# Rescheduling of the output projection and router phase, the last tile's h2 transposes, and the overflow-routing work over the first expert steps

A Trainium2 kernel in raw Bass, reviewed for correctness before it was run.

## The reference

~~~python
import jax, jax.numpy as jnp
from jax import lax
import numpy as np
D_MODEL = 1024
BATCH = 1
SEQ = 512
DEPTH = 1
DEC_BATCH = 8
DEC_SEQ = 4
PAST_LEN = 4096
PAGE_SIZE = 128
MIX_WIDTH = D_MODEL
POOL_WIDTH = MIX_WIDTH // 2
POOL_WINDOWS = (2, 4, 8, 16)
POOL_GROUPS = len(POOL_WINDOWS)
POOL_GROUP_DIM = POOL_WIDTH // POOL_GROUPS
POOL_BUF = max(POOL_WINDOWS) - 1
SGU_WIDTH = MIX_WIDTH - POOL_WIDTH
SGU_HEADS = 4
SGU_HEAD_DIM = SGU_WIDTH // SGU_HEADS
CHUNK = 128
IN_WIDTH = POOL_WIDTH + 2 * SGU_WIDTH
N_EXPERTS = 32
TOP_K = 4
D_FF = D_MODEL
SWIGLU_LIMIT = 7.0
SWIGLU_ALPHA = 1.702
MOE_BLOCK = 128
PLE_DIM = 256
RMS_EPS = 1e-6
LN_EPS = 1e-5
kernel_name = "hybrid_pool_sgu_moe_decoder_step"
def rmsnorm(x, g):
    xf = x.astype(jnp.float32)
    y = xf * lax.rsqrt(jnp.mean(xf * xf, axis=-1, keepdims=True) + RMS_EPS)
    return (y * g.astype(jnp.float32)).astype(x.dtype)
def head_layernorm(v, g, b):
    vf = v.astype(jnp.float32)
    mu = jnp.mean(vf, axis=-1, keepdims=True)
    var = jnp.mean(jnp.square(vf - mu), axis=-1, keepdims=True)
    y = (vf - mu) * lax.rsqrt(var + LN_EPS) * g.astype(jnp.float32) + b.astype(jnp.float32)
    return y.astype(v.dtype)
def pool_mix(z, prefix, pos0, w_pool, pool_scale):
    B, L, _ = z.shape
    ext = jnp.concatenate([prefix.astype(z.dtype), z], axis=1)
    cs = jnp.cumsum(ext.astype(jnp.float32), axis=1)
    cs = jnp.pad(cs, ((0, 0), (1, 0), (0, 0)))
    pos = pos0 + jnp.arange(L)
    outs = []
    for g, w in enumerate(POOL_WINDOWS):
        cols = slice(g * POOL_GROUP_DIM, (g + 1) * POOL_GROUP_DIM)
        hi = cs[:, POOL_BUF + 1:POOL_BUF + 1 + L, cols]
        lo = cs[:, POOL_BUF + 1 - w:POOL_BUF + 1 - w + L, cols]
        cnt = jnp.minimum(w, pos + 1).astype(jnp.float32)[None, :, None]
        outs.append((hi - lo) / cnt)
    pooled = jnp.stack(outs, axis=2)
    diff = pooled - z.astype(jnp.float32).reshape(B, L, POOL_GROUPS, POOL_GROUP_DIM)
    y = jnp.einsum('blgc,gcd->blgd', diff.astype(z.dtype), w_pool) * pool_scale
    return y.reshape(B, L, POOL_WIDTH), ext[:, -POOL_BUF:]
def sgu_mix(v, w_s, b_s):
    B, L, H, dh = v.shape
    n_chunks = -(-L // CHUNK)
    pad = n_chunks * CHUNK - L
    vp = jnp.pad(v, ((0, 0), (0, pad), (0, 0), (0, 0))).reshape(B, n_chunks, CHUNK, H, dh)
    mask = jnp.tril(jnp.ones((CHUNK, CHUNK), dtype=bool))
    ws = jnp.where(mask[None], w_s, jnp.zeros_like(w_s))
    mixed = jnp.einsum('hij,bcjhd->bcihd', ws, vp) + b_s.T[None, None, :, :, None]
    return mixed.reshape(B, n_chunks * CHUNK, H, dh)[:, :L]
def mixer(h, pool_prefix, pos0, w_in, w_pool, pool_scale, sgu_ln_g, sgu_ln_b, sgu_w, sgu_b, w_out):
    B, L, _ = h.shape
    z = h @ w_in
    z_pool = z[..., :POOL_WIDTH]
    z_uv = jax.nn.gelu(z[..., POOL_WIDTH:], approximate=False)
    u = z_uv[..., :SGU_WIDTH].reshape(B, L, SGU_HEADS, SGU_HEAD_DIM)
    v = z_uv[..., SGU_WIDTH:].reshape(B, L, SGU_HEADS, SGU_HEAD_DIM)
    a_out, pool_buf = pool_mix(z_pool, pool_prefix, pos0, w_pool, pool_scale)
    v = head_layernorm(v, sgu_ln_g, sgu_ln_b)
    b_out = (u * sgu_mix(v, sgu_w, sgu_b)).reshape(B, L, SGU_WIDTH)
    mix = jnp.concatenate([a_out, b_out], axis=-1) @ w_out
    return mix, pool_buf, v.reshape(B, L, SGU_WIDTH)
def moe(h, w_router, b_router, w_up, b_up, w_down, b_down):
    B, L, D = h.shape
    T = B * L
    x = h.reshape(T, D)
    logits = (x @ w_router + b_router).astype(jnp.float32)
    top_logit, top_idx = lax.top_k(logits, TOP_K)
    top_w = jax.nn.softmax(top_logit, axis=-1).astype(x.dtype)
    A = T * TOP_K
    flat_e = top_idx.reshape(-1)
    flat_tok = jnp.arange(A) // TOP_K
    flat_w = top_w.reshape(-1)
    order = jnp.argsort(flat_e)
    sorted_e = flat_e[order]
    counts = jnp.bincount(flat_e, length=N_EXPERTS)
    padded = (counts + MOE_BLOCK - 1) // MOE_BLOCK * MOE_BLOCK
    pad_end = jnp.cumsum(padded)
    pad_start = pad_end - padded
    sort_start = jnp.cumsum(counts) - counts
    dest = pad_start[sorted_e] + (jnp.arange(A) - sort_start[sorted_e])
    n_blocks = -(-A // MOE_BLOCK) + N_EXPERTS
    n_slots = n_blocks * MOE_BLOCK
    slot_tok = jnp.full((n_slots,), T, dtype=jnp.int32).at[dest].set(flat_tok[order].astype(jnp.int32))
    slot_w = jnp.zeros((n_slots,), x.dtype).at[dest].set(flat_w[order])
    block_e = jnp.minimum(jnp.searchsorted(pad_end, jnp.arange(n_blocks) * MOE_BLOCK, side='right'),
                          N_EXPERTS - 1)
    x_pad = jnp.concatenate([x, jnp.zeros((1, D), x.dtype)], axis=0)
    xb = x_pad[slot_tok].reshape(n_blocks, MOE_BLOCK, D)
    def expert_block(args):
        xe, e = args
        gu = xe @ w_up[e] + b_up[e]
        glu = jnp.minimum(gu[:, :D_FF], SWIGLU_LIMIT)
        lin = jnp.clip(gu[:, D_FF:], -SWIGLU_LIMIT, SWIGLU_LIMIT)
        act = glu * jax.nn.sigmoid(SWIGLU_ALPHA * glu) * (lin + 1.0)
        return act @ w_down[e] + b_down[e]
    yb = lax.map(expert_block, (xb, block_e))
    y = jnp.zeros((T + 1, D), x.dtype).at[slot_tok].add(yb.reshape(n_slots, D) * slot_w[:, None])
    return y[:T].reshape(B, L, D)
def layer(x, p, pool_prefix, pos0, norm_mix, w_in, w_pool, pool_scale, sgu_ln_g, sgu_ln_b,
          sgu_w, sgu_b, w_out, norm_ffn, w_router, b_router, w_up, b_up, w_down, b_down,
          w_ple_gate, w_ple_proj):
    mix, pool_buf, v = mixer(rmsnorm(x, norm_mix), pool_prefix, pos0, w_in, w_pool, pool_scale,
                             sgu_ln_g, sgu_ln_b, sgu_w, sgu_b, w_out)
    x = x + mix
    x = x + moe(rmsnorm(x, norm_ffn), w_router, b_router, w_up, b_up, w_down, b_down)
    x = x + jax.nn.sigmoid(x @ w_ple_gate) * (p.astype(x.dtype) @ w_ple_proj)
    return x, pool_buf, v
def setup_inputs(seed: int = 0) -> dict:
    key = jax.random.key(seed)
    ks = jax.random.split(key, 32)
    f32 = jnp.float32
    nrm = lambda k, shape, scale: jax.random.normal(k, shape, f32) * scale
    return {
        "x_prompt": nrm(ks[0], (BATCH, SEQ, D_MODEL), 1.0),
        "x_sample": nrm(ks[1], (DEC_BATCH, DEC_SEQ, D_MODEL), 1.0),
        "state_pool": nrm(ks[2], (DEPTH, DEC_BATCH, POOL_BUF, POOL_WIDTH), 1.0),
        "p_prompt": nrm(ks[3], (DEPTH, BATCH, SEQ, PLE_DIM), 1.0),
        "p_sample": nrm(ks[4], (DEPTH, DEC_BATCH, DEC_SEQ, PLE_DIM), 1.0),
        "norm_mix": 1.0 + nrm(ks[5], (DEPTH, D_MODEL), 0.01),
        "w_in": nrm(ks[6], (DEPTH, D_MODEL, IN_WIDTH), D_MODEL ** -0.5),
        "w_pool": nrm(ks[7], (DEPTH, POOL_GROUPS, POOL_GROUP_DIM, POOL_GROUP_DIM), POOL_GROUP_DIM ** -0.5),
        "pool_scale": 1.0 + nrm(ks[8], (DEPTH, POOL_GROUPS, POOL_GROUP_DIM), 0.1),
        "sgu_ln_g": 1.0 + nrm(ks[9], (DEPTH, SGU_HEADS, SGU_HEAD_DIM), 0.01),
        "sgu_ln_b": nrm(ks[10], (DEPTH, SGU_HEADS, SGU_HEAD_DIM), 0.01),
        "sgu_w": nrm(ks[11], (DEPTH, SGU_HEADS, CHUNK, CHUNK), CHUNK ** -0.5),
        "sgu_b": 1.0 + nrm(ks[12], (DEPTH, SGU_HEADS, CHUNK), 0.1),
        "w_out": nrm(ks[13], (DEPTH, MIX_WIDTH, D_MODEL), MIX_WIDTH ** -0.5),
        "norm_ffn": 1.0 + nrm(ks[14], (DEPTH, D_MODEL), 0.01),
        "w_router": nrm(ks[15], (DEPTH, D_MODEL, N_EXPERTS), D_MODEL ** -0.5),
        "b_router": nrm(ks[16], (DEPTH, N_EXPERTS), 0.01),
        "w_up": nrm(ks[17], (DEPTH, N_EXPERTS, D_MODEL, 2 * D_FF), D_MODEL ** -0.5),
        "b_up": nrm(ks[18], (DEPTH, N_EXPERTS, 2 * D_FF), 0.01),
        "w_down": nrm(ks[19], (DEPTH, N_EXPERTS, D_FF, D_MODEL), D_FF ** -0.5),
        "b_down": nrm(ks[20], (DEPTH, N_EXPERTS, D_MODEL), 0.01),
        "w_ple_gate": nrm(ks[21], (DEPTH, D_MODEL, D_MODEL), D_MODEL ** -0.5),
        "w_ple_proj": nrm(ks[22], (DEPTH, PLE_DIM, D_MODEL), PLE_DIM ** -0.5),
        "norm_final": 1.0 + nrm(ks[23], (D_MODEL,), 0.01),
    }
def reference(x_prompt, x_sample, state_pool, p_prompt, p_sample, norm_mix, w_in, w_pool,
              pool_scale, sgu_ln_g, sgu_ln_b, sgu_w, sgu_b, w_out, norm_ffn, w_router, b_router,
              w_up, b_up, w_down, b_down, w_ple_gate, w_ple_proj, norm_final):
    xp, xs = x_prompt, x_sample
    zero_prefix = jnp.zeros((x_prompt.shape[0], POOL_BUF, POOL_WIDTH), x_prompt.dtype)
    pool_p, pool_s, v_s = [], [], []
    for i in range(DEPTH):
        lw = (norm_mix[i], w_in[i], w_pool[i], pool_scale[i], sgu_ln_g[i], sgu_ln_b[i], sgu_w[i],
              sgu_b[i], w_out[i], norm_ffn[i], w_router[i], b_router[i], w_up[i], b_up[i],
              w_down[i], b_down[i], w_ple_gate[i], w_ple_proj[i])
        xp, bp, _ = layer(xp, p_prompt[i], zero_prefix, 0, *lw)
        xs, bs, vs = layer(xs, p_sample[i], state_pool[i], PAST_LEN, *lw)
        pool_p.append(bp)
        pool_s.append(bs)
        v_s.append(vs)
    y_prompt = rmsnorm(xp, norm_final)
    y_sample = rmsnorm(xs, norm_final)
    new_pool_prompt = jnp.stack(pool_p, axis=0)
    new_pool_sample = jnp.stack(pool_s, axis=0)
    new_sgu_v_sample = jnp.stack(v_s, axis=0)
    return (y_prompt, y_sample, new_pool_prompt, new_pool_sample, new_sgu_v_sample)
_drawn_inputs = setup_inputs
def setup_inputs(seed=0):
    import zlib
    import numpy as np
    out = dict(_drawn_inputs(seed))
    spreads = {}
    factors = {'sgu_ln_g': 19.588,
     'sgu_ln_b': 65.024,
     'b_up': 8.0,
     'b_down': 59.875,
     'norm_final': 194.799,
     'norm_mix': 2.748,
     'norm_ffn': 10.959,
     'b_router': 8.0}
    for name, (base, spread) in spreads.items():
        noise = np.random.default_rng([zlib.crc32(name.encode()), seed]).standard_normal(out[name].shape)
        drawn = base * np.exp(spread * noise) if base else spread * noise
        out[name] = __import__('jax').numpy.asarray(drawn.astype(out[name].dtype))
    for name, factor in factors.items():
        out[name] = (out[name] * factor).astype(out[name].dtype)
    return out
~~~

## The kernel before

This version passed the check below.

Parts that the change does not touch are left out, as marked.

~~~python
from contextlib import ExitStack
import concourse.bass as bass
from concourse import mybir
F32 = mybir.dt.float32
F32R = mybir.dt.float32r
I32 = mybir.dt.int32
U32 = mybir.dt.uint32
ALU = mybir.AluOpType
ACT = mybir.ActivationFunctionType
AX = mybir.AxisListType
P = 128
RING = 6
SPLIT = 3
UP_CHUNKS = 8
DN_CHUNKS = 4
STEP_CHUNKS = UP_CHUNKS + DN_CHUNKS
FIRST_GATHER = 7
NO_ROW = 4096
def build(nc, x_prompt, x_sample, state_pool, p_prompt, p_sample, norm_mix, w_in, w_pool, pool_scale,
          sgu_ln_g, sgu_ln_b, sgu_w, sgu_b, w_out, norm_ffn, w_router, b_router, w_up, b_up, w_down,
          b_down, w_ple_gate, w_ple_proj, norm_final,
          y_prompt, y_sample, new_pool_prompt, new_pool_sample, new_sgu_v):
    SEQ, D = x_prompt.shape[1:]
    DB, DS = x_sample.shape[:2]
    NS = DB * DS
    T = SEQ + NS
    TT = SEQ // P + 1
    LAST = TT - 1
    NT = [P] * LAST + [NS]
    PW = state_pool.shape[3]
    PB = state_pool.shape[2]
    G = PW // P
    LASTG = G - 1
    WINDOWS = (2, 4, 8, 16)
    KD = D // P
    IN = w_in.shape[2]
    SG = (IN - PW) // 2
    E = w_router.shape[2]
    FF = w_down.shape[2]
    TOPK = 4
    PD = w_ple_proj.shape[1]
    KP = PD // P
    OVER = T * TOPK // P - 1
    NBLK = E + OVER + 2
    LEAD = 16
    SB = LEAD + DS
    EXT = LEAD + SEQ + DB * SB
    NORM_EPS, LN_EPS = 1e-6, 1e-5
    LIMIT, ALPHA = 7.0, 1.702
    xn_dram = nc.dram_tensor("xn_rows", [T, D], F32, kind="Internal").ap()
    y4_dram = nc.dram_tensor("expert_rows", [T * TOPK, D], F32, kind="Internal").ap()
# ... lines 52 to 54 left out
    with ctx:
        def sb(name, shape, dt=F32, scope=ctx):
            return scope.enter_context(nc.sbuf_tensor(name, shape, dt))
        def sem(name):
            return ctx.enter_context(nc.semaphore(name))
# ... lines 60 to 260 left out
        HT = T // 2
        assert SEQ > HT
        POOL_STORES = 2 + DB
        YB = 2
        YK = (yk0, yk1)
        ple = [ple0[:], ple1[:]] + [ple_rest[:, t] for t in range(TT - 2)]
        ps = ctx.enter_context(nc.psum_tensor("ps", [P, 8, 512], F32))
        START = [("xT", 0), ("xT", 1), ("v", 0), ("xT", 2), ("v", 1), ("xT", 3), ("v", 2), ("xT", 4), ("misc", 0), ("v", 3),
                 ("blockw", 0), ("v", 4)]
        assert TT == 5
        JOBS = [(name, "A" if name[0] == "v" else "V") for name in START]
# ... lines 272 to 275 left out
        JOB = {name: n for n, (name, _) in enumerate(JOBS)}
        EMPTIED = {}
# ... lines 278 to 347 left out
        s_lused = sem("chunk_lo_used")
        s_mixlo = sem("mix_low_parts")
        s_gated = sem("gated_products")
        s_woh = sem("w_out_high_parts")
        s_wol = sem("w_out_low_parts")
        s_outa = sem("last_tile_half_summed")
        s_pout = sem("pools_stored")
        s_outp = sem("out_summed")
        s_outd = sem("out_added")
        s_h2p = sem("h2_transposed")
        s_h2d = sem("h2T_copied")
        s_lgp = sem("logits_summed")
        s_lgd = sem("logits_scaled")
        s_rkp = sem("ranks_summed")
        s_rkd = sem("ranks_read")
        s_cntp = sem("counts_summed")
        s_cntd = sem("counts_read")
        s_pTp = sem("p_transposed")
        s_pTd = sem("pT_copied")
# ... lines 367 to 433 left out
        TORD = (LAST, *range(LAST))
        BORD = (0, LAST, *range(1, LAST))
        PLE_BANK = {1: 0, 2: 0, 3: 6, 4: 0}
        BD_BANK = (2, 2, 2, 2, 6)
# ... lines 438 to 452 left out
        def _(sp):
# ... lines 454 to 505 left out
            def load_dn(J, s, e, c):
                raw_free(J, s)
                sp.dma_start(raw[:, slot(s), :].rearrange("p (j n) -> p j n", j=2),
                             dn_dram[bass.ds(e * DN_CHUNKS + c, 1), :, :, :].rearrange(
                                 "a p j n -> p (a j) n")).then_inc(ring[s % RING], 16)
            def step(J, e_up, e_dn):
                for c in range(UP_CHUNKS):
                    load_up(J, UP_CHUNKS + c, e_up, c)
# ... lines 514 to 532 left out
            with sp.Fori(0, E - 1) as J:
                step(J, J + 1, J)
            sp.wait_ge(s_route, 1)
            n_over = sp.value_load(over_i[0:1, 0:1], min_val=0, max_val=OVER)
            with sp.If(n_over > 0):
# ... lines 538 to 545 left out
            J = n_over + (E - 1)
# ... lines 547 to 574 left out
        def _(pool):
            chain = [0]
            def link(ins):
                chain[0] += 1
                ins.then_inc(s_pchain, 1)
                pool.wait_ge(s_pchain, chain[0])
            pool.memset(resid[:, LAST, :], 0.0).then_inc(s_resid0, 1)
# ... lines 582 to 628 left out
            for g in range(G):
# ... lines 630 to 635 left out
                for i in range(g + 1):
# ... lines 637 to 642 left out
                    else:
                        ins.then_inc(s_sum, 1)
                    src = dst
            pool.wait_ge(s_job, JOB[("u", G - 1)] + 1)
# ... lines 647 to 659 left out
            def gather(u, col):
                used = u if isinstance(u, int) else pool.to_reg(u)
                pool.wait_ge(s_xzero, 1)
                if not (isinstance(u, int) and u == 0):
                    pool.wait_ge(s_xtp, used)
                for t in range(TT):
                    pool.wait_ge(s_xrow[t], 16)
                pool.indirect_dma_start(x_rows[:], None, xn_dram[:, :], bass.IndirectOffsetOnAxis(ap=col, axis=0),
                                        bounds_check=last_token, oob_is_err=False).then_inc(s_gather, 16)
            def scatter(u):
                ready = u + 1 if isinstance(u, int) else pool.to_reg(u + 1)
                pool.wait_ge(s_route, 1)
                pool.wait_ge(s_stage, ready)
                pool.wait_ge(s_y, ready)
                pool.indirect_dma_start(y4_dram[:, :], bass.IndirectOffsetOnAxis(ap=scatter_col[:, 0:1], axis=0),
                                        y_rows[:], None,
                                        bounds_check=last_row, oob_is_err=False).then_inc(s_scat, 16)
            def step(J):
                pool.wait_ge(s_stage, J if isinstance(J, int) else pool.to_reg(J))
                gather(J + 2, gather_col[:, 0:1])
                scatter(J - 1)
# ... lines 681 to 684 left out
            step(1)
            pool.wait_ge(s_route, 1)
            n_over = pool.value_load(over_i[0:1, 0:1], min_val=0, max_val=OVER)
            with pool.Fori(2, E - 1) as J:
# ... lines 689 to 699 left out
        def _(act):
# ... lines 701 to 708 left out
            def x_high(t):
                job_filled(act, ("xT", t))
                act.activation(xTh[:, :, t * P:t * P + NT[t]],
                               banks(("xT", t)).rearrange("p a (b n) -> p (a b) n", n=P)[:, :, 0:NT[t]],
                               ACT.Copy).then_inc(s_xh, 1)
            def w_v_high(i):
                act.wait_ge(ld[("w_v", "w_v2")[i]], 16)
                act.activation(w_v_hi[:, w_z_halves[i], :], w_v_sb[:, w_z_halves[i], :], ACT.Copy).then_inc(s_wvh, 1)
            def v_out(t):
                job_filled(act, ("v", t))
# ... lines 719 to 734 left out
            for i, ks in enumerate(w_z_halves):
                act.activation(w_z_hi[i][:], w_z_sb[:, ks, :], ACT.Copy).then_inc(s_wzh, 1)
            for t in range(2, TT):
                v_out(t)
            act.wait_ge(ld["w_u"], 32)
            act.activation(w_u_hi[:], w_u_sb[:], ACT.Copy).then_inc(s_wuh, 1)
            act.wait_ge(s_ext0, 2)
            act.wait_ge(s_emptied["V"], EMPTIED[("misc", 0)])
            for g in range(G):
# ... lines 744 to 749 left out
                act.activation(ext[:, g, LEAD + SEQ:].rearrange("p (b s) -> p b s", b=DB)[:, :, LEAD:],
                               new.rearrange("p (b s) -> p b s", b=DB), ACT.Copy).then_inc(s_emptied["A"], 1)
            job_filled(act, ("newpool", 0))
            act.activation(pool_rows[0:PB, :], bank(("newpool", 0))[0:PB, :], ACT.Copy).then_inc(s_achain, 1)
            act.activation(pool_rows_s[0:NS, :], bank(("newpool", 0), 1)[0:NS, :], ACT.Copy).then_inc(s_emptied["A"], 1)
            act.wait_ge(s_achain, 1)
            act.dma_start(new_pool_prompt[0, 0], pool_rows[0:PB, :]).then_inc(s_pout, 16)
# ... lines 757 to 759 left out
            for g in range(G):
                name = ("u", g)
                if g == LASTG:
                    act.wait_ge(ld["w_out"], 16)
                    act.wait_ge(s_pout, 16 * POOL_STORES)
                    act.activation(w_out_hi0[:], w_out_a[:, 0], ACT.Copy).then_inc(s_woh, 1)
                    act.activation(w_out_hi1[:], w_out_a[:, 1], ACT.Copy).then_inc(s_woh, 1)
                job_filled(act, name)
                act.activation(uT[:, g, :].rearrange("p (b n) -> p b n", b=2), banks(name)[:, :, 0:HT],
                               ACT.Gelu).then_inc(s_emptied["A"], 1)
            act.wait_ge(s_v, TT)
            act.dma_start(new_sgu_v.rearrange("a b s c -> (a b s) c"), v_sb[0:NS, LAST, :]).then_inc(s_out, 16)
            act.activation(w_out_hi23[:], w_out_a[:, 2:4], ACT.Copy).then_inc(s_woh, 1)
            act.wait_ge(s_mix, 2 * G)
            act.wait_ge(s_out, 16)
# ... lines 775 to 778 left out
            for i in range(2):
                act.wait_ge(ld[("w_out2", "w_out3")[i]], 16)
                act.activation(w_out_hi_b[:, 2 * i:2 * i + 2], w_out_b[:, 2 * i:2 * i + 2], ACT.Copy).then_inc(s_woh, 1)
            def square2(t):
                act.wait_ge(s_outd, t + 1)
                act.wait_ge(s_sq, TT + t)
                act.activation(junk2[:], resid[:, t, :], ACT.Square, accum_out=sq2[:, t:t + 1]).then_inc(s_sq, 1)
            def bias_high():
                act.wait_ge(ld["bias"], 80)
                act.activation(bias_hl[0:2 * E, 0:2 * FF], bias_raw[0:2 * E, 0:2 * FF], ACT.Copy)
                act.activation(bias_hl[0:3 * E, 2 * FF:], bias_raw[0:3 * E, 2 * FF:], ACT.Copy).then_inc(s_bias_hi, 1)
            def exponentials(t):
                act.wait_ge(s_top, t + 1)
                act.activation(exps[:, t, :], top8[:, t, 0:TOPK], ACT.Exp, bias=neg_max[:, t:t + 1],
                               accum_out=exp_sum[:, t:t + 1]).then_inc(s_exp, 1)
            bias_high()
            for t in range(TT):
                square2(t)
                if t >= 1:
                    act.wait_ge(s_lgp, t)
                act.wait_ge(s_h2p, t + 1)
                act.activation(h2T[:], h2_banks.rearrange("p a (b n) -> p (a b) n", n=P), ACT.Copy).then_inc(s_h2d, 1)
                if t > 0:
                    exponentials(t - 1)
            act.wait_ge(s_sq, 2 * TT)
            act.wait_ge(s_pTp, 1)
            act.activation(pT[:, :, 0:SEQ], ps[:, 0:KP, :], ACT.Copy).then_inc(s_pTd, 1)
            act.wait_ge(s_pTp, 2)
            act.activation(pT[:, :, SEQ:T], ps[:, 3, 0:KP * NS].rearrange("p (k n) -> p k n", n=NS), ACT.Copy).then_inc(s_pTd, 1)
            def hi_part(J, s):
                wait_landed(act, J, s)
                wait_split_used(act, s_hused, J, s)
                if not (isinstance(J, int) and STEP_CHUNKS * J + s < SPLIT):
                    wait_lo(act, J, s - SPLIT)
                act.activation(w_hi[:, s % SPLIT, :], raw[:, slot(s), :], ACT.Copy).then_inc(s_hi, 1)
            exponentials(LAST)
            for t in range(TT):
                act.wait_ge(s_xrow[t], 16)
            act.wait_ge(s_outp, TT)
            act.wait_ge(s_lgp, TT)
            hi_part(0, 0)
            hi_part(0, 1)
            hi_part(0, 2)
            act.wait_ge(s_ple0p, 1)
            act.activation(ple0[:], ple_banks.rearrange("p a n -> p (a n)"), ACT.Copy).then_inc(s_ple0d, 1)
            def xT_high(u):
                act.wait_ge(s_xtp, u + 1)
                act.activation(xT_hi[:].rearrange("p k n -> p (k n)"), tp, ACT.Copy).then_inc(s_xhi, 1)
            def aT_high(u):
                act.wait_ge(s_atp, u + 1)
                act.activation(aT_hi[:].rearrange("p k n -> p (k n)"), tp, ACT.Copy).then_inc(s_ahi, 1)
            def swish(u):
                act.wait_ge(s_glu, u + 1)
                act.activation(glu[:], glu[:], ACT.Gelu_apprx_sigmoid).then_inc(s_gs, 1)
            def y_out(u, chunks):
                act.wait_ge(s_lused, chunks)
                if not (isinstance(u, int) and u == 0):
                    act.wait_ge(s_scat, 16 * u)
                act.activation(y_rows[:], dn, ACT.Copy).then_inc(s_y, 1)
            def step(J, first=False):
                for x in range(STEP_CHUNKS):
                    hi_part(J, UP_CHUNKS + x)
                    if x == 0 and first:
                        swish(0)
                    if x == 1 and first:
                        act.wait_ge(s_gTp, 1)
                        act.activation(gatesT[:], gates_banks.rearrange("p a n -> p (a n)")[:, 0:T], ACT.Copy).then_inc(s_gthi, 1)
                    if x == 2 and not first:
                        y_out(J - 1, STEP_CHUNKS * J + UP_CHUNKS)
# ... lines 848 to 857 left out
            step(1)
            act.wait_ge(s_route, 1)
            n_over = act.value_load(over_i[0:1, 0:1], min_val=0, max_val=OVER)
            with act.Fori(2, E - 1) as J:
# ... lines 862 to 866 left out
            J = n_over + (E - 1)
            def gate_high(c):
                wait_landed(act, J, STEP_CHUNKS + c)
                act.activation(gate_hi[c][:].rearrange("p j n -> p (j n)"), raw[:, slot(c), :], ACT.Copy).then_inc(s_ghi, 1)
            hi_part(J, UP_CHUNKS)
            hi_part(J, UP_CHUNKS + 1)
# ... lines 873 to 879 left out
            def ple_out(t):
# ... lines 881 to 883 left out
                act.activation(ple[t][0:NT[t]], pair(PLE_BANK[t])[0:NT[t]].rearrange("p a n -> p (a n)"),
                               ACT.Copy).then_inc(s_ple, 1)
            gate_high(0)
            gate_high(1)
# ... lines 888 to 894 left out
            def x2_high(i):
# ... lines 896 to 899 left out
                act.activation(x2T_hi[:, i % 2, :, 0:n],
                               x2_bank(i).rearrange("p a (b n) -> p (a b) n", n=P)[:, :, 0:n], ACT.Copy).then_inc(s_x2h, 1)
            def gate_sigmoid(i):
                if i >= 2:
# ... lines 904 to 917 left out
            act.wait_ge(s_gmm, 1)
            act.activation(gate[0:NS, 0, :], gate_bank(0)[NS:2 * NS].rearrange("p a n -> p (a n)"), ACT.Copy).then_inc(s_glow, 1)
            gate_sigmoid(0)
            for i in range(2, TT):
# ... lines 922 to 938 left out
        def _(pe):
# ... lines 940 to 1045 left out
            for g in range(G):
# ... lines 1047 to 1050 left out
                if g == LASTG - 1:
                    gating_products(LASTG)
            pe.wait_ge(ld["router"], 32)
            pe.wait_ge(s_const, 11)
            def out_part(i, ks, part):
# ... lines 1056 to 1058 left out
                if first:
# ... lines 1060 to 1063 left out
                    else:
                        pe.wait_ge(s_outd, i - 1)
                if i == 0:
                    if part == 0:
                        pe.wait_ge(s_woh, w_out_part(ks[-1]))
                        pe.wait_ge(s_mix, (2 * (G - 1) if ks[-1] < LASTG else 2 * G - 1) if ks[-1] < G else 2 * G)
                    elif part == 1:
                        if ks[-1] < G:
# ... lines 1072 to 1082 left out
                            rows_k = ext_hi[:, k, LEAD + i * P:LEAD + i * P + n] if k < G else uT_hi[:, k - G, cols]
                        w = w_out_lo(k) if part == 2 else w_out_hi(k)
                        mm = pe.matmul(out_banks(i)[0:n, b, :], rows_k, w[:, b * 512:(b + 1) * 512], start=(first and k == 0),
                                       stop=(last and k == KD - 1), skip_group_check=True)
                if last:
                    mm.then_inc(s_outp, 1)
                elif i == LAST and part == 2:
                    mm.then_inc(s_outa, 1)
            def h2_transposes(t):
                pe.wait_ge(s_outd, t + 1)
                if t == 0:
                    pe.wait_ge(s_emptied["V"], EMPTIED[("gating", LASTG)])
                else:
                    pe.wait_ge(s_h2d, t)
                for k in range(KD):
                    mm = pe.transpose(h2_banks[:, k // 4, (k % 4) * P:(k % 4 + 1) * P], resid[:, t, k * P:(k + 1) * P], ident[:])
                mm.then_inc(s_h2p, 1)
            def router(t):
                if t == 0:
                    pe.wait_ge(s_emptied["A"], EMPTIED[("u", LASTG)])
                else:
                    pe.wait_ge(s_lgd, t)
                pe.wait_ge(s_h2d, t + 1)
                pe.wait_ge(s_wr, 1)
                for k in range(KD):
                    mm = pe.matmul(logits_bank[:, 0:E], h2T[:, k, :], w_router_sb[:, k, :], start=(k == 0), stop=(k == KD - 1))
                mm.then_inc(s_lgp, 1)
            def ranks(t):
                n = NT[t]
                if t > 0:
# ... lines 1113 to 1118 left out
            def slots(t):
                if t == 0:
                    pe.wait_ge(s_outd, TT)
                pe.wait_ge(s_picks, t + 1)
                for k in range(TOPK):
# ... lines 1124 to 1134 left out
            out_part(1, halves[1], 0)
            h2_transposes(0)
            out_part(1, halves[1], 1)
            router(0)
            out_part(1, halves[1], 2)
            for i in range(2, TT):
                out_part(i, halves[0], 0)
                if i == 2:
                    ranks(0)
                out_part(i, halves[0], 1)
                h2_transposes(i - 1)
                out_part(i, halves[0], 2)
                out_part(i, halves[1], 0)
                router(i - 1)
                out_part(i, halves[1], 1)
                out_part(i, halves[1], 2)
                ranks(i - 1)
            pe.wait_ge(ld["p"], 32)
            pe.wait_ge(s_outd, LAST)
            for t in range(LAST):
                for k in range(KP):
                    mm = pe.transpose(ps[:, k, t * P:(t + 1) * P], p_sb[:, t, k * P:(k + 1) * P], ident[:])
            mm.then_inc(s_pTp, 1)
            h2_transposes(LAST)
            for k in range(KP):
                mm = pe.transpose(ps[:, 3, k * NS:(k + 1) * NS], p_sb[0:NS, LAST, k * P:(k + 1) * P], ident[0:NS, 0:NS])
# ... lines 1161 to 1179 left out
            slots(LAST)
            def gates_transposes():
                pe.wait_ge(s_gates, 1)
                pe.wait_ge(s_ple0d, 1)
                for t in range(TT):
                    mm = pe.transpose(gates_banks[:, t // 4, (t % 4) * P:(t % 4) * P + NT[t]],
                                      gates[0:NT[t], t].rearrange("p g e -> p (g e)"), ident[0:NT[t], 0:NT[t]])
                mm.then_inc(s_gTp, 1)
            def over_slots():
                pe.wait_ge(s_y, 1)
                for k in range(TOPK):
                    pe.wait_ge(s_overpicks, k + 1)
                    for t in range(TT):
                        mm = pe.matmul(over_sum, (over_picks_a, over_picks_b)[k // 2][:, k % 2, t, :], over_rows[:, t, k, :],
                                       start=(k == 0 and t == 0), stop=(k == TOPK - 1 and t == LAST))
                mm.then_inc(s_overps, 1)
            def x_transposes(u):
                pe.wait_ge(s_gather, 16 * u + 16)
                if not (isinstance(u, int) and u <= 1):
# ... lines 1199 to 1204 left out
            def a_transposes(u):
# ... lines 1206 to 1209 left out
                mm.then_inc(s_atp, 1)
            def hi_products(J, s, out, parts, fresh=False, late_low=0):
                wait_hi(pe, J, s)
                for xs in (0, 1):
# ... lines 1214 to 1227 left out
            def up_bias(u, half):
                if half == 0:
                    pe.wait_ge(s_oh, u + 1)
                for c in range(half * FF, (half + 1) * FF, 512):
                    pe.matmul(gu[:, c:c + 512], oh_up[:], bias_hl[:, c:c + 512], start=True, stop=False, skip_group_check=True)
            def up_start(u, late_low=False):
                pe.wait_ge(s_xhi, u + 1)
                if not late_low:
# ... lines 1236 to 1252 left out
            def dn_start(u):
                pe.wait_ge(s_ahi, u + 1)
                pe.wait_ge(s_alo, u + 1)
                if not (isinstance(u, int) and u == 0):
                    pe.wait_ge(s_y, u)
            def step(J, first=False, over=False):
                up_start(J + 1, late_low=first)
                for c in range(UP_CHUNKS):
# ... lines 1261 to 1286 left out
            up_bias(0, 1)
            embedding(ple_banks, 0, bs=(1,)).then_inc(s_ple0p, 1)
            pe.wait_ge(s_cntd, 1)
            x_transposes(0)
            pe.wait_ge(s_xhi, 1)
            for c in range(UP_CHUNKS):
                up_hi(0, c, c, late_low=int(c == 0))
                if c > 0:
                    up_lo(0, c - 1, c - 1)
                if c == UP_CHUNKS - 2:
                    x_transposes(1)
            up_lo(0, UP_CHUNKS - 1, UP_CHUNKS - 1)
            gates_transposes()
            step(0, first=True)
            step(1, over=True)
            pe.wait_ge(s_route, 1)
            n_over = pe.value_load(over_i[0:1, 0:1], min_val=0, max_val=OVER)
            with pe.Fori(2, E - 1) as J:
                step(J)
            with pe.If(n_over > 0):
                with pe.Fori(0, OVER) as b:
                    with pe.If(b < n_over):
                        step(b + (E - 1))
            J = n_over + (E - 1)
            a_transposes(J)
            dn_lo(J, UP_CHUNKS - 1, DN_CHUNKS - 1)
            def b_down_sum(j):
                t = BORD[j]
                if j > 0:
                    pe.wait_ge(s_bd, j if BD_BANK[j] == 2 else j - 1)
                for b in range(2):
                    mm = pe.matmul(pair(BD_BANK[j])[0:NT[t], b, :], gatesT[:, t * P:t * P + NT[t]],
                                   bias_hl[:, 2 * FF + b * 512:2 * FF + (b + 1) * 512], start=True, stop=True)
                mm.then_inc(s_bdp, 1)
            def tail_embedding(t):
                if t > 1:
                    pe.wait_ge(s_ple, t - 1 if t == 2 else t - 2)
                embedding(pair(PLE_BANK[t]), t).then_inc(s_plep, 1)
            tail_embedding(1)
# ... lines 1326 to 1340 left out
            def x2_transposes(i):
# ... lines 1342 to 1351 left out
                mm.then_inc(s_x2tp, 1)
            def gate_products(i, x, rows, b, w, start=False, stop=False):
                for k in range(KD):
                    cols = slice(b * 512, (b + 1) * 512)
# ... lines 1356 to 1389 left out
        def _(dve):
            chain = [0]
            def link(ins):
                chain[0] += 1
                ins.then_inc(s_chain, 1)
                dve.wait_ge(s_chain, chain[0])
            dve.wait_ge(s_ident, 1)
# ... lines 1397 to 1407 left out
            def x_low(t):
                dve.wait_ge(s_xh, t + 1)
                cols = slice(t * P, t * P + NT[t])
                ins = dve.tensor_tensor(xTl[:, :, cols], banks(("xT", t)).rearrange("p a (b n) -> p (a b) n", n=P)[:, :, 0:NT[t]],
                                        xTh[:, :, cols].bitcast(F32), ALU.subtract)
                ins.then_inc(s_emptied["V"], 1)
            def w_v_low(i):
                dve.wait_ge(s_wvh, i + 1)
# ... lines 1416 to 1521 left out
            for h in range(G):
                few = bank(name)[0:NS, h * DS:(h + 1) * DS].rearrange("p (o s) -> p o s", o=1).to_broadcast([NS, DB, DS])
                ins = dve.tensor_tensor(block_w[0:NS, h, :].rearrange("p (b s) -> p b s", b=DB), few, same_seq[0:NS], ALU.mult)
            ins.then_inc(s_emptied["V"], 1)
            dve.wait_ge(s_const, 1 + G)
            link(dve.reciprocal(head_fix[:], head_fix[:]))
# ... lines 1528 to 1552 left out
            def logits_top(t):
                dve.wait_ge(s_lgp, t + 1)
                dve.wait_ge(s_rstd, TT + t + 1)
                dve.scalar_tensor_tensor(out=logits[:, t, :], in0=logits_bank[:, 0:E], scalar=rstd2[:, t:t + 1], in1=b_router_sb[:],
# ... lines 1557 to 1569 left out
                dve.tensor_tensor(chosen_row[:, t], chosen[:, t],
                                  row_code[:, t, :].rearrange("p (k o) -> p k o", o=1).to_broadcast([P, TOPK, E]), ALU.mult)
            def ranks(t):
                dve.wait_ge(s_rkp, t + 1)
                dve.tensor_tensor(route_tmp[:, t], chosen[:, t],
# ... lines 1575 to 1582 left out
            dve.wait_ge(s_const, 11)
            dve.wait_ge(ld["router"], 32)
            dve.tensor_tensor(w_router_sb[:], w_router_sb[:], gain2T[:].rearrange("p (k o) -> p k o", o=1).to_broadcast([P, KD, E]),
                              ALU.mult).then_inc(s_wr, 1)
# ... lines 1587 to 1594 left out
            dve.wait_ge(s_bias_hi, 1)
            dve.wait_ge(s_bzero, 2)
            dve.tensor_tensor(bias_hl[E:2 * E, 0:2 * FF], bias_raw[E:2 * E, 0:2 * FF],
                              bias_hl[E:2 * E, 0:2 * FF].bitcast(F32), ALU.subtract).then_inc(s_bias, 1)
            dve.tensor_tensor(bias_hl[2 * E:3 * E, 2 * FF:], bias_raw[2 * E:3 * E, 2 * FF:],
                              bias_hl[2 * E:3 * E, 2 * FF:].bitcast(F32), ALU.subtract).then_inc(s_bias, 1)
            for i in range(TT):
                if i > 0:
                    logits_top(i - 1)
                dve.wait_ge(s_outp, i + 1)
                for b in range(2):
                    x = resid[0:NT[i], i, b * 512:(b + 1) * 512]
                    ins = dve.tensor_tensor(x, x, out_banks(i)[0:NT[i], b, :], ALU.add)
                ins.then_inc(s_outd, 1)
                if i > 0:
                    ranks(i - 1)
                dve.wait_ge(s_sq, TT + i + 1)
                dve.tensor_scalar(var2[:, i:i + 1], sq2[:, i:i + 1], 1.0 / D, NORM_EPS, ALU.mult, ALU.add).then_inc(s_var, 1)
                dve.wait_ge(s_rstd, TT + i + 1)
                if i >= 1:
                    dve.wait_ge(s_xrow[i - 1], 16)
                dve.scalar_tensor_tensor(out=xn2[:], in0=resid[:, i, :], scalar=rstd2[:, i:i + 1], in1=gain2[:],
                                         op0=ALU.mult, op1=ALU.mult).then_inc(s_xn, 1)
            logits_top(LAST)
            def lo_part(J, s):
                wait_split_used(dve, s_lused, J, s)
                wait_hi(dve, J, s)
# ... lines 1622 to 1629 left out
                                  slot_iota[:].rearrange("p (o n) -> p o n", o=1).to_broadcast([P, TT, P]),
                                  over_pos[:, :, k:k + 1].to_broadcast([P, TT, P]), ALU.is_equal).then_inc(s_overpicks, 1)
            ranks(LAST)
            dve.wait_ge(s_slp, 1)
            dve.tensor_scalar(code_of[:, 0:E], slot_cols, float(NO_ROW), None, ALU.add).then_inc(s_sld, 1)
            dve.wait_ge(s_sld, 1)
            dve.tensor_scalar(token_of[:, 0:E], code_of[:, 0:E], 2, None, ALU.logical_shift_right).then_inc(s_code, 1)
            dve.wait_ge(s_cntp, 1)
            dve.tensor_copy(count[:], count_cols).then_inc(s_cntd, 1)
            lo_part(0, 0)
            dve.wait_ge(s_cntd, 1)
            dve.tensor_scalar(over_depth[:], pos[:], float(2 * P), None, ALU.is_ge)
            link(dve.tensor_scalar(over[:], count[:], float(P + 1), None, ALU.is_ge))
            for m in range(2, TT):
                if m > 2:
                    dve.scalar_tensor_tensor(out=over_depth[:], in0=pos[:], scalar=float(m * P), in1=over_depth[:],
                                             op0=ALU.is_ge, op1=ALU.add)
                link(dve.scalar_tensor_tensor(out=over[:], in0=count[:], scalar=float(m * P + 1), in1=over[:],
                                              op0=ALU.is_ge, op1=ALU.add))
# ... lines 1649 to 1651 left out
            link(dve.tensor_tensor(over_from[:], over_end[:], over[:], ALU.subtract))
            dve.tensor_scalar(over_pos[:], over_pos[:], float(P), None, ALU.subtract)
            dve.memset(gates[:, :, 3, :], 0.0)
            dve.wait_ge(s_exp, TT)
            link(dve.reciprocal(exp_rcp[:], exp_sum[:]))
            link(dve.tensor_tensor(topw[:], exps[:], exp_rcp[:].rearrange("p (t o) -> p t o", o=1).to_broadcast([P, TT, TOPK]),
                                   ALU.mult))
            link(dve.tensor_tensor(route_tmp[:], chosen[:], by_choice(topw[:]).to_broadcast([P, TT, TOPK, E]), ALU.mult))
            dve.tensor_copy(block_expert[:, 0:E], expert_iota[:])
            dve.wait_ge(s_xhi, 1)
            dve.tensor_tensor(xT_lo[:].rearrange("p k n -> p (k n)"), tp, xT_hi[:].rearrange("p k n -> p (k n)").bitcast(F32),
                              ALU.subtract).then_inc(s_xlo, 1)
            LINKS = 1
            moe = {"base": 0, "n": 0}
            def mlink(ins):
                moe["n"] += 1
                ins.then_inc(s_chain, 1)
                dve.wait_ge(s_chain, moe["base"] + moe["n"])
            def stage_scatter(u):
                if not (isinstance(u, int) and u == 0):
# ... lines 1672 to 1699 left out
            def over_routing(x):
# ... lines 1701 to 1716 left out
                if x == 8:
                    mlink(dve.tensor_reduce(block_expert[:, E:], over_cmp, AX.X, ALU.add))
                    dve.tensor_copy(block_expert_i[:], block_expert[:]).then_inc(s_route, 1)
                    dve.wait_ge(s_route, 1)
            def over_codes():
                dve.wait_ge(s_overps, 1)
                mlink(dve.tensor_scalar(code_of[:, E:], over_sum, float(NO_ROW), None, ALU.add))
                dve.tensor_scalar(token_of[:, E:], code_of[:, E:], 2, None, ALU.logical_shift_right).then_inc(s_overd, 1)
                dve.wait_ge(s_overd, 1)
            def step(J, first=False, over=False):
                for x in range(STEP_CHUNKS):
                    if x == 1 and first:
                        activation(0)
                    lo_part(J, UP_CHUNKS + x)
                    if first and x == 2:
                        dve.wait_ge(s_gthi, 1)
                        dve.tensor_tensor(gatesT[E:2 * E, :], gates_banks[E:2 * E].rearrange("p a n -> p (a n)")[:, 0:T],
                                          gatesT[E:2 * E, :].bitcast(F32), ALU.subtract).then_inc(s_gTd, 1)
                    if first:
                        over_routing(x)
                    if over and x < TOPK:
                        over_pick(x)
                    if over and x == 7:
                        over_codes()
                    if x == 4:
                        aT_low(J)
                    if x == 6:
                        stage(J)
# ... lines 1745 to 1751 left out
            for c in range(1, UP_CHUNKS):
                lo_part(0, c)
                if c == 1:
                    mlink(dve.tensor_reduce(gates[:, :, 0, :], route_tmp[:].rearrange("p t k e -> p t e k"), AX.X, ALU.add))
                    for g in range(1, 3):
                        ins = dve.tensor_copy(gates[:, :, g, :], gates[:, :, 0, :])
                    ins.then_inc(s_gates, 1)
                if c == 3:
                    bias_picks(1)
                if c == 5:
                    mlink(dve.tensor_tensor(route_tmp[:], chosen[:],
                                            over_from[:].rearrange("p (o a e) -> p o a e", o=1, a=1).to_broadcast([P, TT, TOPK, E]),
                                            ALU.mult))
            clamps(0, UP_CHUNKS)
            xT_low(1)
            step(0, first=True)
            step(1, over=True)
            before_steps = moe["base"] + moe["n"] - 2 * LINKS
            dve.wait_ge(s_route, 1)
            n_over = dve.value_load(over_i[0:1, 0:1], min_val=0, max_val=OVER)
            with dve.Fori(2, E - 1) as J:
                moe["base"] = J * LINKS + before_steps
                moe["n"] = 0
                step(J)
                assert moe["n"] == LINKS
            with dve.If(n_over > 0):
                with dve.Fori(0, OVER) as b:
                    with dve.If(b < n_over):
                        moe["base"] = (b + (E - 1)) * LINKS + before_steps
                        moe["n"] = 0
                        step(b + (E - 1))
            J = n_over + (E - 1)
# ... lines 1784 to 1806 left out
            tail = [0]
            def tlink(ins):
                tail[0] += 1
                ins.then_inc(s_tchain, 1)
                dve.wait_ge(s_tchain, tail[0])
            def combine(i, ks=range(TOPK)):
# ... lines 1813 to 1816 left out
                for k in ks:
# ... lines 1818 to 1823 left out
                    else:
                        ins.then_inc(s_comb, 1)
            def x2_low(i):
                dve.wait_ge(s_x2h, i + 1)
# ... lines 1828 to 1883 left out
_INS = ["x_prompt", "x_sample", "state_pool", "p_prompt", "p_sample", "norm_mix", "w_in", "w_pool", "pool_scale",
        "sgu_ln_g", "sgu_ln_b", "sgu_w", "sgu_b", "w_out", "norm_ffn", "w_router", "b_router", "w_up", "b_up",
        "w_down", "b_down", "w_ple_gate", "w_ple_proj", "norm_final"]
_OUTS = [(1, 512, 1024), (8, 4, 1024), (1, 1, 15, 512), (1, 8, 15, 512), (1, 8, 4, 512)]
def kernel(**inputs):
# ... lines 1889 to 1894 left out
    for name in _INS:
        a = _np.ascontiguousarray(inputs[name])
        arrays[f"in_{name}_dram"] = a
        args.append(nc.dram_tensor(f"in_{name}_dram", a.shape, _mybir.dt.from_np(a.dtype), kind="ExternalInput").ap())
    for i, shape in enumerate(_OUTS):
        args.append(nc.dram_tensor(f"out_{i}_dram", shape, _mybir.dt.from_np(_np.dtype("float32")), kind="ExternalOutput").ap())
# ... lines 1901 to 1904 left out
~~~

## The change

The change shortens the path from the output projection into the expert loop. The last tile's h2 transposes start once half of its residual is added, and the vector engine copies them out in two halves. On the tensor engine the transposes, router and ranks for tiles 1 to 3 are issued earlier among the projection parts. Overflow routing is spread over expert steps 0 and 1, with its picks and slot sums in step 2, so that the early steps carry less vector work.

~~~diff
--- before.py
+++ after.py
@@ -353,8 +353,10 @@
         s_outa = sem("last_tile_half_summed")
         s_pout = sem("pools_stored")
         s_outp = sem("out_summed")
         s_outd = sem("out_added")
+        s_outh = sem("last_tile_half_added")
+        s_h2h = sem("last_tile_half_transposed")
         s_h2p = sem("h2_transposed")
         s_h2d = sem("h2T_copied")
         s_lgp = sem("logits_summed")
         s_lgd = sem("logits_scaled")
@@ -667,9 +669,8 @@
                 pool.indirect_dma_start(x_rows[:], None, xn_dram[:, :], bass.IndirectOffsetOnAxis(ap=col, axis=0),
                                         bounds_check=last_token, oob_is_err=False).then_inc(s_gather, 16)
             def scatter(u):
                 ready = u + 1 if isinstance(u, int) else pool.to_reg(u + 1)
-                pool.wait_ge(s_route, 1)
                 pool.wait_ge(s_stage, ready)
                 pool.wait_ge(s_y, ready)
                 pool.indirect_dma_start(y4_dram[:, :], bass.IndirectOffsetOnAxis(ap=scatter_col[:, 0:1], axis=0),
                                         y_rows[:], None,
@@ -793,12 +794,13 @@
                                accum_out=exp_sum[:, t:t + 1]).then_inc(s_exp, 1)
             bias_high()
             for t in range(TT):
                 square2(t)
-                if t >= 1:
-                    act.wait_ge(s_lgp, t)
-                act.wait_ge(s_h2p, t + 1)
-                act.activation(h2T[:], h2_banks.rearrange("p a (b n) -> p (a b) n", n=P), ACT.Copy).then_inc(s_h2d, 1)
+                if t < LAST:
+                    if t >= 1:
+                        act.wait_ge(s_lgp, t)
+                    act.wait_ge(s_h2p, t + 1)
+                    act.activation(h2T[:], h2_banks.rearrange("p a (b n) -> p (a b) n", n=P), ACT.Copy).then_inc(s_h2d, 1)
                 if t > 0:
                     exponentials(t - 1)
             act.wait_ge(s_sq, 2 * TT)
             act.wait_ge(s_pTp, 1)
@@ -1088,14 +1090,20 @@
                     mm.then_inc(s_outp, 1)
                 elif i == LAST and part == 2:
                     mm.then_inc(s_outa, 1)
             def h2_transposes(t):
-                pe.wait_ge(s_outd, t + 1)
+                if t < LAST:
+                    pe.wait_ge(s_outd, t + 1)
+                else:
+                    pe.wait_ge(s_outh, 1)
                 if t == 0:
                     pe.wait_ge(s_emptied["V"], EMPTIED[("gating", LASTG)])
                 else:
                     pe.wait_ge(s_h2d, t)
                 for k in range(KD):
+                    if t == LAST and k == KD // 2:
+                        mm.then_inc(s_h2h, 1)
+                        pe.wait_ge(s_outd, TT)
                     mm = pe.transpose(h2_banks[:, k // 4, (k % 4) * P:(k % 4 + 1) * P], resid[:, t, k * P:(k + 1) * P], ident[:])
                 mm.then_inc(s_h2p, 1)
             def router(t):
                 if t == 0:
@@ -1140,16 +1148,16 @@
             for i in range(2, TT):
                 out_part(i, halves[0], 0)
                 if i == 2:
                     ranks(0)
+                h2_transposes(i - 1)
                 out_part(i, halves[0], 1)
-                h2_transposes(i - 1)
                 out_part(i, halves[0], 2)
+                router(i - 1)
                 out_part(i, halves[1], 0)
-                router(i - 1)
                 out_part(i, halves[1], 1)
+                ranks(i - 1)
                 out_part(i, halves[1], 2)
-                ranks(i - 1)
             pe.wait_ge(ld["p"], 32)
             pe.wait_ge(s_outd, LAST)
             for t in range(LAST):
                 for k in range(KP):
@@ -1185,9 +1193,9 @@
                     mm = pe.transpose(gates_banks[:, t // 4, (t % 4) * P:(t % 4) * P + NT[t]],
                                       gates[0:NT[t], t].rearrange("p g e -> p (g e)"), ident[0:NT[t], 0:NT[t]])
                 mm.then_inc(s_gTp, 1)
             def over_slots():
-                pe.wait_ge(s_y, 1)
+                pe.wait_ge(s_y, 2)
                 for k in range(TOPK):
                     pe.wait_ge(s_overpicks, k + 1)
                     for t in range(TT):
                         mm = pe.matmul(over_sum, (over_picks_a, over_picks_b)[k // 2][:, k % 2, t, :], over_rows[:, t, k, :],
@@ -1292,17 +1300,17 @@
             for c in range(UP_CHUNKS):
                 up_hi(0, c, c, late_low=int(c == 0))
                 if c > 0:
                     up_lo(0, c - 1, c - 1)
-                if c == UP_CHUNKS - 2:
-                    x_transposes(1)
             up_lo(0, UP_CHUNKS - 1, UP_CHUNKS - 1)
+            x_transposes(1)
             gates_transposes()
             step(0, first=True)
-            step(1, over=True)
+            step(1)
+            step(2, over=True)
             pe.wait_ge(s_route, 1)
             n_over = pe.value_load(over_i[0:1, 0:1], min_val=0, max_val=OVER)
-            with pe.Fori(2, E - 1) as J:
+            with pe.Fori(3, E - 1) as J:
                 step(J)
             with pe.If(n_over > 0):
                 with pe.Fori(0, OVER) as b:
                     with pe.If(b < n_over):
@@ -1600,15 +1608,24 @@
                               bias_hl[2 * E:3 * E, 2 * FF:].bitcast(F32), ALU.subtract).then_inc(s_bias, 1)
             for i in range(TT):
                 if i > 0:
                     logits_top(i - 1)
+                if i == LAST:
+                    ranks(LAST - 1)
                 dve.wait_ge(s_outp, i + 1)
                 for b in range(2):
                     x = resid[0:NT[i], i, b * 512:(b + 1) * 512]
                     ins = dve.tensor_tensor(x, x, out_banks(i)[0:NT[i], b, :], ALU.add)
+                    if i == LAST and b == 0:
+                        ins.then_inc(s_outh, 1)
                 ins.then_inc(s_outd, 1)
-                if i > 0:
+                if 0 < i < LAST:
                     ranks(i - 1)
+                if i == LAST:
+                    dve.wait_ge(s_h2h, 1)
+                    dve.tensor_copy(h2T[:, 0:KD // 2, :], h2_banks[:, 0, :].rearrange("p (b n) -> p b n", n=P))
+                    dve.wait_ge(s_h2p, TT)
+                    dve.tensor_copy(h2T[:, KD // 2:, :], h2_banks[:, 1, :].rearrange("p (b n) -> p b n", n=P)).then_inc(s_h2d, 1)
                 dve.wait_ge(s_sq, TT + i + 1)
                 dve.tensor_scalar(var2[:, i:i + 1], sq2[:, i:i + 1], 1.0 / D, NORM_EPS, ALU.mult, ALU.add).then_inc(s_var, 1)
                 dve.wait_ge(s_rstd, TT + i + 1)
                 if i >= 1:
@@ -1635,9 +1652,8 @@
             dve.wait_ge(s_sld, 1)
             dve.tensor_scalar(token_of[:, 0:E], code_of[:, 0:E], 2, None, ALU.logical_shift_right).then_inc(s_code, 1)
             dve.wait_ge(s_cntp, 1)
             dve.tensor_copy(count[:], count_cols).then_inc(s_cntd, 1)
-            lo_part(0, 0)
             dve.wait_ge(s_cntd, 1)
             dve.tensor_scalar(over_depth[:], pos[:], float(2 * P), None, ALU.is_ge)
             link(dve.tensor_scalar(over[:], count[:], float(P + 1), None, ALU.is_ge))
             for m in range(2, TT):
@@ -1657,8 +1673,9 @@
             link(dve.tensor_tensor(topw[:], exps[:], exp_rcp[:].rearrange("p (t o) -> p t o", o=1).to_broadcast([P, TT, TOPK]),
                                    ALU.mult))
             link(dve.tensor_tensor(route_tmp[:], chosen[:], by_choice(topw[:]).to_broadcast([P, TT, TOPK, E]), ALU.mult))
             dve.tensor_copy(block_expert[:, 0:E], expert_iota[:])
+            lo_part(0, 0)
             dve.wait_ge(s_xhi, 1)
             dve.tensor_tensor(xT_lo[:].rearrange("p k n -> p (k n)"), tp, xT_hi[:].rearrange("p k n -> p (k n)").bitcast(F32),
                               ALU.subtract).then_inc(s_xlo, 1)
             LINKS = 1
@@ -1722,18 +1739,18 @@
                 dve.wait_ge(s_overps, 1)
                 mlink(dve.tensor_scalar(code_of[:, E:], over_sum, float(NO_ROW), None, ALU.add))
                 dve.tensor_scalar(token_of[:, E:], code_of[:, E:], 2, None, ALU.logical_shift_right).then_inc(s_overd, 1)
                 dve.wait_ge(s_overd, 1)
-            def step(J, first=False, over=False):
+            def step(J, first=False, second=False, over=False):
                 for x in range(STEP_CHUNKS):
                     if x == 1 and first:
                         activation(0)
                     lo_part(J, UP_CHUNKS + x)
                     if first and x == 2:
                         dve.wait_ge(s_gthi, 1)
                         dve.tensor_tensor(gatesT[E:2 * E, :], gates_banks[E:2 * E].rearrange("p a n -> p (a n)")[:, 0:T],
                                           gatesT[E:2 * E, :].bitcast(F32), ALU.subtract).then_inc(s_gTd, 1)
-                    if first:
+                    if first and x < 4 or second and x >= 4:
                         over_routing(x)
                     if over and x < TOPK:
                         over_pick(x)
                     if over and x == 7:
@@ -1764,13 +1781,14 @@
                                             ALU.mult))
             clamps(0, UP_CHUNKS)
             xT_low(1)
             step(0, first=True)
-            step(1, over=True)
-            before_steps = moe["base"] + moe["n"] - 2 * LINKS
+            step(1, second=True)
+            step(2, over=True)
+            before_steps = moe["base"] + moe["n"] - 3 * LINKS
             dve.wait_ge(s_route, 1)
             n_over = dve.value_load(over_i[0:1, 0:1], min_val=0, max_val=OVER)
-            with dve.Fori(2, E - 1) as J:
+            with dve.Fori(3, E - 1) as J:
                 moe["base"] = J * LINKS + before_steps
                 moe["n"] = 0
                 step(J)
                 assert moe["n"] == LINKS
~~~

## The check

The check is the build for the chip, then a run in the instruction-level simulator with its race detector on. The run must end, and the outputs must be finite and agree with the reference within bounds. The ways it can end:

A. it passes
B. a data race: two accesses to the same memory (SBUF, PSUM or DRAM) that nothing orders, a PSUM bank conflict among them
C. a semaphore race: a wait that different increments can meet, or an increment or clear that is not ordered with a wait and can change what the wait sees
D. deadlock or hang: instructions wait on each other for ever, whether the build finds the cycle, the simulator stops, or the run times out
E. NaN or inf turns up in an output or on the way
F. wrong values: finite, but they differ from the reference by more than the check allows
G. a read of memory that was never written or still holds another tile's data, or an access out of bounds
H. the build refuses the kernel: no space, an operand or instruction that the hardware rules do not allow, or a check of the builder such as low-precision accumulation
I. the chip stops the program with an error

## The review, before the run

Ordered by risk. TT=5, LAST=4, E=32.

**Overflow routing moved later.** `over_routing(8)` raises `s_route`, now in DVE step 1 instead of step 0. `stage(1)` at x=6 of that step should wait for scatter(0) through `stage_scatter`, whose body is mostly left out. Keeping `pool.wait_ge(s_route, 1)` in `scatter` would then close a cycle, so removing it is necessary.
- Scatter's visible inputs stay guarded: `scatter_col` by `s_stage`, `y_rows` by `s_y`.
- Pool and ACT wait for `s_route` only after their own step(1). DVE reaches x=8 needing ACT's hi parts, PE's consumption and scatter(0), among others, and none of these needs `s_route`.
- PE and DVE reach `value_load` after step 2, past the increment.

**Overflow slot sums.** `over_slots` runs in step 2 and waits `s_y >= 2`. That is `y_out(1)`, at x==2 of ACT's step 2. It needs `s_lused >= 32` and `s_scat >= 16`; scatter(0) needs only `s_stage` 1 and `s_y` 1 after gather(3). `over_pick` at x 0..3 and `over_codes` at x==7 keep their old relation to PE.

**Chain counts.** `before_steps = base + n - 3*LINKS`, and the loop starts at J=3, so the first base is `base + n`. This is correct. ACT and Pool still loop from 2, with the same absolute semaphore values.

**Last-tile h2 halves.**
- PE waits `s_outh` 1, then transposes k=0..3, which read resid columns 0:512. DVE may still be adding 512:1024, which is disjoint.
- The k=3 transpose raises `s_h2h`. DVE reads `h2_banks[:, 0, :]` while PE writes bank 1 of the pair, so the two use different banks.
- PE waits `s_outd` TT before k=4, so the later write to `ps[:, 3, ...]` is still ordered after the last add.

**h2T reuse.** DVE's write must follow router(3)'s read. `logits_top(3)` waits `s_lgp >= 4` earlier in DVE's program, so it does. Both copies are plain; the second one's `s_h2d` covers the first in order.

**s_h2d has two producers.** ACT makes four increments and DVE the fifth. The fifth follows `s_h2h`, which follows PE's `s_h2d >= 4` wait, so it cannot satisfy that wait. Router(LAST) needs all five.

**Projection loop.** At i, `h2_transposes(i-1)` needs `s_outd >= i` from DVE iteration i-1. That iteration needs router(i-2) and a complete out_part(i-1), both already issued.
- PE `ranks(i-1)` now precedes the part that raises `s_outp`. DVE runs `logits_top(i-1)` before waiting `s_outp`, so there is no cycle.
- At i=LAST, DVE `ranks(3)` waits `s_rkp` 4, and PE `ranks(3)` precedes the final out_part. This closes.
- DVE now blocks on `s_h2h`, which sits behind PE's `ld["p"]` wait. This hangs only if the p load depended on DVE work after this point. That issue code is hidden, but PE already needed p before router(LAST).

**`lo_part(0, 0)` later.** It is still the first lo part. ACT's hi_part(0,3) waits for it, and DVE's intervening `s_exp` comes before ACT's hi parts. There is no cycle.

**`x_transposes(1)` later.** `tp` was freed by `s_xhi` and `s_xlo` of block 0. A hang would need ACT's hidden `xT_high(1)` to precede hi_part(0,7). DVE's matching `xT_low(1)` stands after all lo parts, which suggests ACT's stands after its hi parts too.

**ACT without the copy.** The `pT` copy still follows all out_parts, through `s_pTp` and `s_sq`. A later PE write to `h2_banks` is safe once router(LAST) has waited on `s_h2d`.

**Numerics.** The same values are copied and the summation order within each PSUM group is unchanged.

**Least trusted place.** The split of `over_routing` between steps 0 and 1. Its scratch `over_hits` now lives across `stage(0)` and `activation(1)`, and `over_cmp` (in `route_tmp`) across `stage(1)`. A hidden alias with one of those buffers would be a race or a read of memory that holds another tile's data. Nothing shown indicates one.

Chances: A 0.66, B 0.10, C 0.04, D 0.11, E 0.01, F 0.04, G 0.02, H 0.02, I 0.00.

Forecast: A

## The result

The version passed the check.

## An earlier try

An earlier version of this change deadlocked:

~~~text
DeadlockException: Deadlock detected!
simulate(): machine quiescent with 15 timeline(s) still parked — deadlock:
  core 0 I-1073: parked on SemWait { wait: SyncWait { sync_type: semaphore, id: 165, ant_name: Some("chunk_lo"), wait_mode: sem_ge_imm, wait_value: Some(28), wait_reg: None }, receive_overhead_ns: 8 }
  core 0 I-1076: parked on DeviceAcquire { device: Engine { engine: Activation, component: WAIT_STAGE }, role: OTHER, parts: DeviceParts { mask: 65535, mode: 0 } }
  core 0 I-3067: parked on DeviceAcquire { device: Engine { engine: PE, component: WAIT_STAGE }, role: OTHER, parts: DeviceParts { mask: 65535, mode: 0 } }
  core 0 I-3067: parked on SemWait { wait: SyncWait { sync_type: semaphore, id: 165, ant_name: Some("chunk_lo"), wait_mode: sem_ge_imm, wait_value: Some(28), wait_reg: None }, receive_overhead_ns: 29 }
  core 0 I-3068: parked on DeviceAcquire { device: Engine { engine: PE, component: WAIT_STAGE }, role: OTHER, parts: DeviceParts { mask: 65535, mode: 0 } }
  core 0 I-3069: parked on DeviceAcquire { device: Engine { engine: PE, component: WAIT_STAGE }, role: OTHER, parts: DeviceParts { mask: 65535, mode: 0 } }
[cut]
~~~

From that version to this one:

~~~diff
--- before.py
+++ after.py
@@ -664,19 +664,18 @@
                 pool.wait_ge(s_xzero, 1)
                 if not (isinstance(u, int) and u == 0):
                     pool.wait_ge(s_xtp, used)
                 for t in range(TT):
                     pool.wait_ge(s_xrow[t], 16)
                 pool.indirect_dma_start(x_rows[:], None, xn_dram[:, :], bass.IndirectOffsetOnAxis(ap=col, axis=0),
                                         bounds_check=last_token, oob_is_err=False).then_inc(s_gather, 16)
             def scatter(u):
                 ready = u + 1 if isinstance(u, int) else pool.to_reg(u + 1)
-                pool.wait_ge(s_route, 1)
                 pool.wait_ge(s_stage, ready)
                 pool.wait_ge(s_y, ready)
                 pool.indirect_dma_start(y4_dram[:, :], bass.IndirectOffsetOnAxis(ap=scatter_col[:, 0:1], axis=0),
                                         y_rows[:], None,
                                         bounds_check=last_row, oob_is_err=False).then_inc(s_scat, 16)
             def step(J):
                 pool.wait_ge(s_stage, J if isinstance(J, int) else pool.to_reg(J))
                 gather(J + 2, gather_col[:, 0:1])
                 scatter(J - 1)
~~~

## Which parts matter

Each of these was run through the same check:

- the change without its part at lines 797 to 1098 (from `if t >= 1:`) of the kernel before: deadlocked ("DeadlockException: Deadlock detected! / simulate(): machine quiescent with 31 timeline(s) still parked — deadlock: /   core 0 I-106: parked on SemWait { wait: SyncWait { sync_type: semaphore, id: 133, ant_name: Some("xn_ready"), wait_mode: sem_ge_imm, wait_value: Some(10), wait_reg: None }, receive_overhead_ns: 0 }")
- the change without its part at lines 1296 to 1611 (from `if c == UP_CHUNKS - 2:`) of the kernel before: deadlocked ("DeadlockException: Deadlock detected! / simulate(): machine quiescent with 8 timeline(s) still parked — deadlock: /   core 0 I-113: parked on SemWait { wait: SyncWait { sync_type: semaphore, id: 165, ant_name: Some("chunk_lo"), wait_mode: sem_ge_imm, wait_value: Some(1), wait_reg: None }, receive_overhead_ns: 0 }")

## Why

**Scatter and `s_route`.** In Pool's code, `step(1)` issues `gather(3)` and then `scatter(0)`. In DVE's code, `step(1, second=True)` runs `stage(1)` at x=6 and reaches `over_routing(8)`, which raises `s_route`, at x=8. If `stage(1)` waits for scatter 0, a `pool.wait_ge(s_route, 1)` inside `scatter` makes the two wait on each other. The earlier try kept that wait and deadlocked. It differs from the passing version by that one line, so it decides the point.

The log fits. Block 0 takes lo parts 0 to 7, step 0 takes 8 to 19, and step 1 takes 20 to 31. With one increment per lo part, `chunk_lo` at 28 needs part 27, which is step 1, x=7. So DVE had not finished that part, and `stage(1)` stands just before it. The body of `stage_scatter` is left out and Pool's and DVE's own park lines are cut. The last link, DVE waiting on `s_scat`, is therefore inferred. In the kernel before, x=8 of step 0 raised `s_route` earlier, and the wait was harmless.

**The last tile's h2 halves.** `s_outh`, `s_h2h` and the fifth `s_h2d` tie PE and DVE together, and the parts only work together.
- Without lines 797 to 1098, nothing raises `s_h2h`. DVE stops at `dve.wait_ge(s_h2h, 1)`, ahead of the last `s_xn` increment. A wait for `xn_ready` at 10 (two rounds of five) is left parked.
- Without lines 1296 to 1611, nothing raises `s_outh`. PE stops at `pe.wait_ge(s_outh, 1)`. DVE gets through its last `xn2` but cannot pass `logits_top(LAST)`, which stands before `lo_part(0, 0)`. A wait for `chunk_lo` at 1 is left parked.

These runs prove the pairing only. The second stops before the expert steps, so it says nothing about the moved `x_transposes(1)` or the new step 2.

**Memory order in those halves.** Transposes k=0 to 3 read columns 0:512, the half whose add raised `s_outh`. `pe.wait_ge(s_outd, TT)` guards k=4 to 7. `k // 4` switches banks exactly where `s_h2h` is raised, so DVE reads bank 0 of the pair while PE writes bank 1. A split at another k would put both engines in one bank (not run). DVE may overwrite `h2T` because `logits_top(3)` has waited for `s_lgp` at 4, which takes over the job of ACT's removed wait.

**Chain count.** Let N be `base + n` before the loop. With `- 3*LINKS` and a first J of 3, the first base is N and the first `mlink` waits for N+1. Leaving `- 2*LINKS` would make it wait for N+2 after only N+1 increments, and DVE would hang (not run).

**Overflow sums.** `over_slots` now runs in step 2 with `pe.wait_ge(s_y, 2)`. ACT's `y_out(1)` meets it with `s_lused` at 32 and `s_scat` at 16, and scatter 0 no longer needs `s_route`. If `over_sum` shares a bank with `dn`, its sums must follow `y_out(1)`'s read of `dn` (its place is left out).

**Not settled.** The moves of `lo_part(0, 0)`, `x_transposes(1)`, `router` and `ranks`, and the value 2 in `over_slots`, were not tested alone. Nothing shown says whether `n_over` was above zero in the passing run, so the overflow loop may not have executed.

## On a chip

The Trainium skill's page "PSUM — Partial Sum Buffer" says that two engines in one bank and quadrant at once raise an error and can corrupt data. On a chip the new overlap of PE transposes and DVE copies therefore rests on the `k // 4` bank split in the code. No chip run is shown, and neither is any timing gain.

## The review in hindsight

The review was right, and its first section decided it. It placed `over_routing(8)` in DVE step 1, set `stage(1)` at x=6 before it, and concluded that keeping the `s_route` wait in `scatter` "would then close a cycle, so removing it is necessary". The earlier try deadlocked with exactly that line present.

It also paired `s_outh`, `s_h2h` and the fifth `s_h2d` with their waits on both engines. The two runs with a part left out bear this out for `s_h2h` and `s_outh`; neither tests the fifth `s_h2d` by itself.

One gap is real but small. It wrote that scatter(0) "needs only `s_stage` 1 and `s_y` 1 after gather(3)" without counting `gather(3)`'s own wait, `pool.wait_ge(s_xtp, used)` with `used` equal to 3. That wait stands ahead of the scatter in Pool's order and depends on transposes whose place in PE's step is left out. The pass closes it.

Its least trusted place, a hidden alias of the `over_routing` scratch, raised nothing in the passing run.

## What to carry to other kernels

When an increment is moved to a later step, list every wait on that semaphore and ask whether any waiter must finish before the engine that raises it can get there. Here one leftover wait in `scatter` was enough to deadlock the kernel. When a hand-off moves from one engine to another, change the producer and the waiter of each new semaphore together: both runs that left one side out stopped. When steps are peeled off a loop, recompute the chain base from the new first trip.
